# A change to a kernel

A Trainium2 kernel in raw Bass. Each change is traced through the code before it is run; then its result is given, and at the end why.

## The inputs

From the reference program:

~~~python
D_MODEL = 1024
BATCH = 1
SEQ = 256
DEPTH = 2
EPS = 1e-6
CHUNK = 128
RET_HEADS = 4
RET_DK = 256
RET_DV = 512
RET_QK = RET_HEADS * RET_DK
RET_V = RET_HEADS * RET_DV
ROPE_BASE = 10000.0
SSD_INNER = 2 * D_MODEL
SSD_HEADDIM = 64
SSD_HEADS = SSD_INNER // SSD_HEADDIM
SSD_GROUPS = 4
SSD_HPG = SSD_HEADS // SSD_GROUPS
SSD_STATE = 128
SSD_CONV = 4
SSD_BC = SSD_GROUPS * SSD_STATE
SSD_CONV_CH = SSD_INNER + 2 * SSD_BC
D_FF = -(-8 * D_MODEL // (3 * 256)) * 256
IN_SIZES = (RET_QK, RET_QK, RET_V, RET_V, SSD_INNER, SSD_CONV_CH, SSD_HEADS, D_MODEL, D_MODEL)
D_IN = sum(IN_SIZES)
GRID_W = 64
CTX_LEN = 256
N_HEADS = 8
Q_LORA = 256
KV_LORA = 128
QK_NOPE = 64
QK_ROPE = 32
V_HEAD = 64
ATT_WIDTH = N_HEADS * V_HEAD
ATT_SCALE = (QK_NOPE + QK_ROPE) ** -0.5
Q_BLOCK = 128
FOURIER_WIDTH = 256
POOL_WINDOWS = (2, 4, 8, 16)
POOL_GROUP = 64
POOL_WIDTH = POOL_GROUP * len(POOL_WINDOWS)
N_BRANCH = 3
PEER_HEADS = 8
N_KEYS = 128
N_EXPERTS = N_KEYS * N_KEYS
def setup_inputs(seed=0):
    out = dict(first_inputs(seed))
    for name, value in second_inputs(seed + 1).items():
        if name != "x":
            out[name + "_2"] = value
    return out
def setup_inputs(seed=0):
    import zlib
    import numpy as np
    out = dict(_drawn_inputs(seed))
    spreads = {}
    factors = {'d_skip': 4.579,
     'ssd_norm_w': 3.056,
     'ctx_2': 3.904,
     'b_mod_2': 3.782,
     'norm1_g_2': 6.611,
     'norm2_g_2': 35.968,
     'b_gate_2': 8.0,
     'q_norm_g_2': 8.0,
     'kv_norm_g_2': 8.0,
     'pool_scale_2': 8.0,
     'final_g_2': 8.335}
    for name, (base, spread) in spreads.items():
        noise = np.random.default_rng([zlib.crc32(name.encode()), seed]).standard_normal(out[name].shape)
        drawn = base * np.exp(spread * noise) if base else spread * noise
        out[name] = __import__('jax').numpy.asarray(drawn.astype(out[name].dtype))
    for name, factor in factors.items():
        out[name] = (out[name] * factor).astype(out[name].dtype)
    return out
~~~

## The kernel

This version passes the check below. Parts that the changes do not touch are left out, as marked.

~~~python
from contextlib import ExitStack
from itertools import chain, cycle
import concourse.bass as bass
from concourse import mybir
import numpy as np
P = 128
EPS = 1e-6
F32 = mybir.dt.float32
U32 = mybir.dt.uint32
ALU = mybir.AluOpType
ACT = mybir.ActivationFunctionType
AX = mybir.AxisListType
# ... lines 13 to 22 left out
def by2(ap):
    return ap.rearrange("p (a n) -> p a n", a=2)
class Arena:
    def __init__(self, base, start, size):
        self.base, self.start, self.size, self.at = base, start, size, 0
    def get(self, n, shape=None, parts=P):
        assert self.at + n <= self.size, (self.at, n, self.size)
        o = self.start + self.at
        self.at += n
        ap = self.base[0:parts, o:o + n]
        if shape is not None and len(shape) == 2:
            ap = ap.rearrange("p (a b) -> p a b", a=shape[0])
        elif shape is not None and len(shape) == 3:
            ap = ap.rearrange("p (a b c) -> p a b c", a=shape[0], b=shape[1])
        return ap
# ... lines 38 to 43 left out
        self.slot, self.ap, self.before = slot, slot.ap, slot.freed
# ... lines 45 to 48 left out
    def free(self, token):
        self.slot.freed = token
class Ring:
    def __init__(self, slots):
        self.slots, self.at = slots, 0
    def take(self):
        s = self.slots[self.at % len(self.slots)]
        self.at += 1
        return Turn(s)
# ... lines 58 to 60 left out
class Use:
    def __init__(self, bank, full=True):
        self.ap = bank.ap
        self.before = (bank.free_sem, bank.frees) if bank.frees else None
        bank.frees += 1
        self.free = (bank.free_sem, bank.frees)
        if full:
            bank.fulls += 1
            self.full = (bank.full_sem, bank.fulls)
class Banks:
    def __init__(self, banks):
        self.banks, self.at = banks, 0
    def take(self, full=True):
        b = self.banks[self.at % len(self.banks)]
        self.at += 1
        return Use(b, full)
class Rstd:
    def __init__(self, sm, n, at, mul, add, before, ss, var, done):
        self.sm, self.n, self.at, self.mul, self.add = sm, n, at, mul, add
        self.before, self.ss, self.var, self.done = before, ss, var, done
PACES = (0.8, 1.8, 1.5, 0.85, 0.46, 0.76)
A_SIZE = 27648
BIG_N = 53208
SIDE = 8300
class Plan:
    def __init__(self, nc, t, out, ctx):
        self.nc, self.t, self.out, self.ctx = nc, t, out, ctx
        self.items, self.sems, self.counts = [], {}, {}
        self.mods = nc.dram_tensor("mods", [2, 2, 6, 1024], F32, kind="Internal").ap()
        self.big = ctx.enter_context(nc.sbuf_tensor("big", [P, BIG_N], F32))
        aps = [ctx.enter_context(nc.psum_tensor(f"bank{i}", [P, 512], F32))[:, :] for i in range(8)]
        self.bank = [Bank(a, self.sem(f"full{i}"), self.sem(f"free{i}")) for i, a in enumerate(aps)]
        whole = Arena(self.big, 0, BIG_N)
# ... lines 94 to 99 left out
        self.rows = whole.get(192, (2, 96))
        self.mcols = whole.get(192, (4, 48))
        self.gcols = whole.get(64, (8, 8))
        self.X = whole.get(2048, (2, 1024))
# ... lines 104 to 127 left out
    def tick(self, name, by=1):
        self.counts[name] = self.counts.get(name, 0) + by
        return (self.sem(name), self.counts[name])
    def put(self, kind, **args):
        self.items.append((kind, args))
    def load(self, ring, src, n):
        w = ring.take()
        w.dst, w.src = w.ap[:, 0:n], src
        return w
    def rstd_of(self, sm, at, mul, add):
        key = "a" if sm is self.small else "b"
        r = Rstd(sm, 1, at, mul, add, self.stat_end.get(key), self.tick("squares_done"), self.tick("var_done"),
                 self.tick("rstd_done"))
        self.stat_end[key] = r.var
        return r
    def rstd(self, sm, n, mul, add, apart=False):
        key = "a" if sm is self.small else "b"
        before, rs = self.stat_end.get(key), []
        for at in range(n if apart else 1):
# ... lines 147 to 150 left out
    def order(self):
        t = self.t
        rings = [Banks(self.bank[i:i + 2]) for i in (0, 2, 4, 6)]
        self.pa, self.py, self.pa2, self.pb = rings
        self.px, self.ps = Banks(self.bank[0:6]), Banks(self.bank[6:8])
        self.put("consts")
        ar = Arena(self.big, self.A0, BIG_N - self.A0)
        self.wx = [Slot(ar.get(2048), self.sem(f"wx{i}")) for i in range(5)]
# ... lines 159 to 188 left out
                yield step
    def x_stream(self, ar):
        yield from self.first_block()
        yield "alone"
# ... lines 193 to 198 stand in the diff
                                   [side.get(2048) for _ in range(3 if l else 4)], side if l else None)
    def context_stream(self):
        ar = Arena(self.big, self.B0, BIG_N - self.B0)
        few = [Slot(ar.get(2048), self.sem(f"wb{i}")) for i in range(2)]
        mark = ar.at
        yield from self.modulation(self.pb, few, ar)
        ar.at = mark
# ... lines 206 to 210 left out
    def context_keys(self):
        ar = Arena(self.big, BIG_N - SIDE, SIDE)
        hT = ar.get(2048, (8, 256))
        mark = ar.at
        h = ar.get(2048, (2, 1024))
        hT_ok = yield from self.modulate(self.ps, self.smallb, self.C, 1, 1, 0, h, hT, self.side_ok)
        ar.at = mark
        self.ctx_kv_ok = yield from self.apart_keys_values(self.ps, Ring(self.wx), self.smallb, ar, 1, hT, hT_ok,
                                                           self.KC, self.VC)
    def first_block(self):
        put, tick, t = self.put, self.tick, self.t
        sm, X = self.small, self.X
        ar = Arena(self.big, self.A0, A_SIZE)
        hT = ar.get(2048, (8, 256))
        wr = Ring([Slot(ar.get(2048), self.sem(f"wa{i}")) for i in range(3)])
        mem = [ar.get(2048) for _ in range(2)]
        tok1, tok2 = [Ring([Slot(by2(m[:, 1024 * i:1024 * i + 1024])) for i in range(2)]) for m in mem]
        wt = [Slot(m, self.sem(f"wt{i}")) for i, m in enumerate(mem)]
        area = ar.get(6144, (24, 256))
        qk, YT = area[:, 16:24, :], area[:, 0:16, :]
        MT = ar.get(2048, (8, 256))
# ... lines 232 to 240 left out
        early, late = [m.rearrange("p a b -> p (a b)")[:, 0:2048].rearrange("p (t d) -> p t d", t=2) for m in (area, MT)]
        self.x_ok = self.x_ok0 = tick("d_x", 16)
        def stats(tt, hn):
            r = self.rstd_of(sm, tt, 1.0 / 1024, EPS)
            put("row_stats", src=X[:, tt, :], dump=hn[:, tt, :], r=r, ready=self.x_ok if tt else self.x_ok0)
            return r
        def scaled(tt, hn, r):
            done = tick("rows_scaled")
            put("row_scale", src=X[:, tt, :], dst=hn[:, tt, :], by=sm[:, 8 + tt:9 + tt], r=r, done=done)
            return done
# ... lines 251 to 258 left out
        for tt in range(2):
            hT_ok = turn(tt, early, None if tt else rs[0], hs[tt], self.col[0, "nmix"])
            yield 1.5
        for l in range(2):
# ... lines 263 to 272 left out
            def begin(kind, w, u, ready=None):
                put(kind, ws=[w], w=w, u=u, hT=hT, ready=ready)
# ... lines 275 to 531 left out
            def mix_out(tt, b):
                u, two = wide.take(), ws[2 * b:2 * b + 2]
                put("mix_out", ws=[] if tt else two, two=two, u=u, MT=MT, tt=tt, ready=None if tt + b else self.mt_ok,
                    X=X[:, tt, 512 * b:512 * b + 512])
# ... lines 536 to 604 left out
        self.x_ok0 = full_rows(0, r0)
        self.first_r = stats(0, late)
        put("ffn_add", us=us[2:4], X=X[:, 1, :])
        self.x_ok = us[3].free
        self.x_ok = full_rows(1, stats(1, late))
        yield 10
    def modulation(self, banks, few, ar):
        put, tick, t = self.put, self.tick, self.t
        c2, c3 = ar.get(16), ar.get(16)
        bm = Ring([Slot(ar.get(512), self.sem(f"d_bm{i}")) for i in range(2)])
        wr = Ring([Slot(ap, self.sem(f"wm{i}")) for i, ap in enumerate([w.ap for w in few] + [ar.get(2048) for _ in range(5)])])
# ... lines 616 to 662 left out
        self.c_ok, self.b_free = u.free, [u.free]
        put("mods_stored", ready=self.mods_ok)
    def mix_phase(self, banks, wr, sm, ar, l, X, vec, rope_on):
        hT = ar.get(2048, (8, 256))
# ... lines 667 to 671 left out
        mark = ar.at
        h = ar.get(2048, (2, 1024))
        hT_ok = yield from self.modulate(banks, sm, X, l, vec, 0, h, hT)
        ar.at = mark
        yield from self.mixer(banks, wr, sm, ar, l, hT, hT_ok, X, vec, rope_on, cs)
    c_ok = first_r = None
    def modulate(self, banks, sm, X, l, vec, which, h, hT, room=None):
        put, tick = self.put, self.tick
        r0, self.first_r = (None, self.first_r) if vec else (self.first_r, None)
        rs = [r0 or self.rstd_of(sm, 0, 1.0 / 1024, EPS), self.rstd_of(sm, 1, 1.0 / 1024, EPS)]
        ready = self.c_ok if vec else self.x_ok
        for tt in range(1 if r0 else 0, 2):
            put("row_stats", src=X[:, tt, :], dump=h[:, tt, :], r=rs[tt], ready=ready, room=room)
        yield 3
        done = [tick("rows_scaled"), tick("rows_scaled_v")]
# ... lines 687 to 689 left out
        gain, shift = self.gcols[:, 4 * l + 2 * vec + which // 3, :], self.mcols[:, 2 * l + vec, 8 * which:8 * which + 8]
        for tt in range(2):
# ... lines 692 to 702 left out
        put, tick, t = self.put, self.tick, self.t
        gb, sc, sh = memory
# ... lines 705 to 709 left out
        full = (self.sem(lane), self.counts[lane])
        def rows(turned):
            put("mod_gain", gb=gb, sc=sc, loaded=full)
            yield 1.3
            for tt in range(2):
                done = tick("mod_rows")
                put("mod_row", h=h[:, tt, :], gain=sc, sh=sh, ready=turned, done=done)
                yield 2.5
            return done
# ... lines 719 to 722 left out
        args = dict(wt=wt, hT=hT, ready=ready, n=n, u=u, tmp=tmp, r=r, scaled=[self.tick("lowrank_rows"), u.free])
# ... lines 724 to 730 left out
        parts = [banks.take() for _ in range(2)]
        args = dict(n=n, tmp=tmp, dst=dst, gcols=gcols, parts=parts, scaled=scaled)
# ... lines 733 to 735 left out
        put, tick, t = self.put, self.tick, self.t
# ... lines 737 to 765 left out
        put, tick, t = self.put, self.tick, self.t
# ... lines 767 to 786 left out
        for at in range(0, 6, 2):
# ... lines 788 to 797 left out
    def mixer(self, banks, wr, sm, ar, l, hT, hT_ok, X, vec, rope_on, cs):
        put, tick, t = self.put, self.tick, self.t
# ... lines 800 to 804 left out
        early = rope_on
# ... lines 806 to 815 left out
        mark = ar.at
# ... lines 817 to 850 left out
        Q = ar.get(2048, (8, 256), parts=96)
# ... lines 852 to 860 left out
        got = {}
# ... lines 862 to 870 left out
        turned = low["parts"][1].free
# ... lines 872 to 916 left out
        if wide:
            yield from self.beside(fill, 11, attend(), 18)
        else:
            yield from attend()
        if not wide or l == 0:
            ar.at = mark
        if not wide:
            if not early:
# ... lines 925 to 933 stand in the diff
            for b in range(3):
                if wide:
                    sgs.append(got["gate", c, b])
                else:
                    sgs.append(gate(b, c, Turn(sg_slots[b])))
# ... lines 939 to 943 left out
            mixed = tick("mixed")
            put("mix", ws=[w], us=us, srcs=((attT, 0, 4), (fT, 4, 2), (pyT, 6, 2)), sgs=sgs, ty=ty,
                MT=MT[:, 2 * c:2 * c + 2, :], done=mixed, ready=[got["aT"], got["f_ok"], got["py_ok"]] if c == 0 else [])
# ... lines 947 to 952 stand in the diff
            done = tick("token_mixed")
# ... lines 954 to 963 stand in the diff
        ar = kept or ar
        SC1 = ar.get(2048, (8, 256))
        rk = dict(cand=ar.get(256, (16, 16)), oh=ar.get(512, (32, 16)), sv=ar.get(32, (2, 16)), si=ar.get(32, (2, 16)),
                  sf=ar.get(32, (2, 16)), tp=ar.get(16).bitcast(U32), ab=ar.get(32, (2, 16)), ia=ar.get(32, (2, 16)),
                  iot=iot, iot_ok=iot_ok, l=l)
        ix_ok, gates_ok, ended = [[None] * 8 for _ in range(2)], {}, {}
        def rank(tt, h, sc, sc_ok, held=None):
            for p in range(2):
                put("rank_keys", src=sc[:, p, :], vals=rk["sv"][:, p, :], idx=rk["si"].bitcast(U32)[:, p, :],
                    ready=sc_ok if p == 0 else None)
                yield 1.8
            put("rank_pairs", tv=tvs[tt][:, h, :], rk=rk)
            yield 2.6
            ix_ok[tt][h] = tick("index_done")
            put("rank_index", rk=rk, dst=[e[:, tt, 16 * h:16 * h + 16] for e in eix], done=ix_ok[tt][h])
            if held:
                held.free(ix_ok[tt][h])
            yield 4.2
        def gates(tt, g):
# ... lines 983 to 990 left out
        scores = []
        asked = []
        def query(i, w=None):
            ws = [] if w else [self.load(wr, t["wpq"][l, i], 2048)]
            w, u, qt = w or ws[0], b2.take(), qts.take()
            w.free(u.full)
            put("peer_q", ws=ws, w=w, u=u, hT=hT, ready=hT_ok if i == 0 else None)
            asked.append((u, qt))
            ended["hT"] = u.full
        def score(i):
            u, qt = asked[i]
            v, sc = b2.take(), SC0.take()
            qt.free(v.full)
# ... lines 1004 to 1018 stand in the diff
            first = ranks(tiles=(0,))
            for i in range(9):
                if i < 8:
                    query(i)
                    yield 7
                    score(i)
# ... lines 1025 to 1031 stand in the diff
        h2 = ar.get(2048, (2, 1024))
        act, gat = ar.get(256, (2, 128)), ar.get(256, (2, 128))
        eix = [ar.get(256, (2, 128)).bitcast(U32) for _ in range(indices)]
        iot = ar.get(16)
        gl = ar.get(128 if vec else 32)
        iot_ok = tick("d_iota_c" if vec else "d_iota_x", 16)
        put("load_iota_c" if vec else "load_iota", dst=iot, done=iot_ok, before=[ready])
        mark = ar.at
        hT = ar.get(2048, (8, 256))
        keys = ar.get(2048, (16, 128))
        keys_ok = tick("d_keys_c" if vec else "d_keys_x", 16)
        put("load_keys_c" if vec else "load_keys", dst=keys, src=t["keys"][l], done=keys_ok, before=[ready])
        hT_ok = yield from self.modulate(banks, sm, X, l, vec, 3, h2, hT)
        return ar, mark, h2, act, gat, eix, gl, hT, hT_ok, keys, dict(keys=keys, keys_ok=keys_ok, iot=iot, iot_ok=iot_ok)
    def peer_c(self, banks, wr, sm, start, size, gslots, l, X):
        put, tick, t = self.put, self.tick, self.t
        got = yield from self.peer_queries(banks, sm, start, size, l, X, 1, self.c_ok, 2)
        ar, mark, h2, act, gat, eix, gl, hT, hT_ok, keys, rest = got
        m3 = ar.at
        kept = Arena(self.big, start + size - 3248, 3248)
        rows = self.modulated_rows(l, 1, 3, "norm2", h2, [ar.get(1024) for _ in range(3)], self.b_free)
        rows_ok = yield from rows(hT_ok)
        ar.at = m3
# ... lines 1055 to 1061 stand in the diff
        m5, m5_ok = wr.slots[wr.at % 2], tick("d_m5_c", 16)
        put("load_row", dst=m5.ap[:, 0:1024], src=self.mods[l, 1, 5:6, :].to_broadcast([P, 1024]), done=m5_ok, before=[m5.freed])
        assert ar.at <= size - 3248
        ar.at = mark
        free = []
# ... lines 1067 to 1070 left out
        second = ranks(tiles=(1,))
# ... lines 1072 to 1076 left out
        for n, (kind, tt, k) in enumerate(steps):
# ... lines 1078 to 1106 left out
            yield 1.5
        end = tick("peer_added")
        put("peer_add", m5=m5.ap[:, 0:1024], loaded=m5_ok, acc=h2, X=X, done=end)
        self.c_ok, self.b_free = end, [end]
# ... lines 1111 to 1147 stand in the diff
            put("load_row", dst=fw, src=t["fnorm"][1].to_broadcast([P, 1024]), done=fw_ok, before=[self.x_ok])
        by_pe = [[Use(banks.banks[2 * tt + i]) for i in range(2)] for tt in range(2)]
        pairs, free = [], []
        def more(ap, freed=None):
            s = Slot(ap, self.sem(f"pair{len(pairs)}"))
            s.count, s.freed = self.pair_counts.get(len(pairs), 0), freed
            pairs.append(s)
# ... lines 1155 to 1162 stand in the diff
            more(w.ap, w.freed)
            lent.append((w, pairs[-1]))
        lend(self.wx[3])
        lend(self.wx[4])
        for ap in places[-2:]:
            more(ap, rows_ok)
# ... lines 1169 to 1186 left out
        def rows_up(tt, rows, args):
            ok = tick("act_done")
# ... lines 1189 to 1212 left out
        at = 0
        for n, (tt, k) in enumerate(steps):
# ... lines 1215 to 1257 left out
def group(pe, o, pairs):
    n = len(pairs)
    for i, (a, b) in enumerate(pairs):
        last = pe.matmul(o, a, b, start=(i == 0), stop=(i == n - 1))
    return last
def tokens_first(pe, u, wt, hT, n=256, tiles=(0, 1)):
    o = by2(u.ap[:, 0:2 * n])
    for tt in tiles:
        last = group(pe, o[:, tt, :], [(hT[:, k, tt * P:tt * P + P], wt[:, k, 0:n]) for k in range(hT.shape[1])])
    return last
def channels_first(pe, u, wt, hT, blocks=(0, 1)):
    o = by2(u.ap)
    for i in blocks:
        last = group(pe, o[:, i, :], [(wt[:, k, i * P:i * P + P], hT[:, k, :]) for k in range(hT.shape[1])])
    return last
def turned(u, n):
    return u.ap[:, 0:n * P].rearrange("p (n t) -> p n t", n=n)
def tensor_program(pe, p):
    ident, umask, ones = p.ident, p.umask, p.ones
    def opened(u):
        if u.before:
            pe.wait_ge(*u.before)
    def k8(w):
        return w.dst.rearrange("p (k n) -> p k n", k=8)
# ... lines 1282 to 1290 left out
        for _ in range(n):
            pe.matmul(u.ap[:, 0:256], ident, p.masks, start=True, stop=True)
    def row_turn(src, us, ready, r=None, **_):
# ... lines 1294 to 1306 left out
        tokens_first(pe, u, k8(ws[0]), hT, n=32).then_inc(u.full[0], 1)
# ... lines 1308 to 1333 left out
        tokens_first(pe, u, k8(w), hT, tiles=(0,))
    def tokens_ended(w, u, hT):
        tokens_first(pe, u, k8(w), hT, tiles=(1,)).then_inc(u.full[0], 1)
# ... lines 1337 to 1342 left out
        for tt, u in enumerate(us):
# ... lines 1344 to 1355 left out
        for h, d, ok, y in ys:
# ... lines 1357 to 1397 left out
        wk = w.dst.rearrange("p (k n) -> p k n", k=16)
        opened(u)
        for ok in ready:
# ... lines 1401 to 1405 left out
        wk = w.dst.rearrange("p (k n) -> p k n", k=16)
        for ok in ready:
# ... lines 1408 to 1425 left out
        wk = by2(w.dst)
# ... lines 1427 to 1440 left out
        for i, (w, done) in enumerate(zip(three, dones)):
# ... lines 1442 to 1469 left out
    def col_turn(h, us, done, r=None, **_):
# ... lines 1471 to 1481 left out
        for ok in ready or ():
            pe.wait_ge(*ok)
        pe.wait_ge(*ws[0].full)
        tokens_first(pe, u, wt, hT, n=n).then_inc(u.full[0], 1)
    def low_turn(n, tmp, parts, scaled, **_):
        for tt, v in enumerate(parts):
# ... lines 1488 to 1509 left out
        for tt, u in enumerate(vu):
# ... lines 1511 to 1525 left out
    def att_score(q, pairs, h, u, ready, **_):
        opened(u)
        for ok in ready:
            pe.wait_ge(*ok)
# ... lines 1530 to 1545 left out
    def fourier(ws, u, ua, uf, hT, zfT, AB, **_):
# ... lines 1547 to 1551 left out
        for tt, v in enumerate(ua):
            opened(v)
            group(pe, v.ap, [(zfT[:, k, tt * P:tt * P + P], FC[:, k, :]) for k in range(2)]).then_inc(v.full[0], 1)
# ... lines 1555 to 1580 left out
    def token_gate(ws, u, hT, **_):
        channel_chunk(u, ws[0], hT)
    def mix(ws, us, srcs, ready, **_):
        wk = k8(ws[0])
        for ok in ready:
            pe.wait_ge(*ok)
        pe.wait_ge(*ws[0].full)
        for u, (src, k0, n) in zip(us, srcs):
            o = by2(u.ap)
            opened(u)
            for m in range(2):
                last = group(pe, o[:, m, :], [(wk[:, k0 + k, m * P:m * P + P], src[:, k, :]) for k in range(n)])
            last.then_inc(u.full[0], 1)
    def token_out(ws, u, MT, ready, **_):
# ... lines 1595 to 1600 stand in the diff
        channel_chunk(u, w, hT)
    def peer_scores(u, qt, keys, i, ready, keys_ok, **_):
        o = by2(u.ap)
        opened(u)
        if keys_ok:
            pe.wait_ge(*keys_ok)
        pe.wait_ge(*ready)
        for tt in range(2):
# ... lines 1609 to 1612 left out
    def up_pe(row, full, d, diag, us, k, done, **_):
# ... lines 1614 to 1623 left out
    kinds = dict(consts=consts, row_turn=row_turn, dt=dt, dt_sums=dt_sums, channels_begun=channels_begun,
                 tokens_begun=tokens_begun, branch_begun=branch_begun, conv_in=conv_in, gate_in=gate_in,
                 xs_turn=xs_turn, group_mask=group_mask, heads=heads, heads_end=heads_end, group_turn=group_turn,
                 v_in=v_in, rope_in=rope_in, scores=scores, score_v=score_v, head_turn=group_turn,
                 branch_gate=branch_gate, branch_out=branch_out, mix_out=mix_out, ffn_in=ffn_in, ffn_begun=ffn_begun, ffn_second=ffn_second,
# ... lines 1629 to 1635 stand in the diff
def vector_program(v, p):
    step_sem = p.sem("vector_step")
    steps = [0]
    def step(inst):
# ... lines 1640 to 1664 left out
    def row_stats(r, **_):
# ... lines 1666 to 1726 left out
        v.scalar_tensor_tensor(conv["dst"], h, 1.0, c, ALU.add, ALU.mult).then_inc(conv["done"][0], 1)
# ... lines 1728 to 1732 left out
        v.scalar_tensor_tensor(gate["dst"], gate["h"].ap, 1.0, by2(u.ap), ALU.add, ALU.mult).then_inc(u.free[0], 1)
# ... lines 1734 to 1755 left out
        for tt in range(2):
# ... lines 1757 to 1790 left out
        for tt, u in enumerate(yp):
# ... lines 1792 to 1798 left out
        to = c.ap[:, 0:256] if c else MT
# ... lines 1800 to 1842 left out
        for ok in ready:
# ... lines 1844 to 1855 left out
        src = turned(u, 4).rearrange("p b (j r) -> p r j b", j=4)[:, 0:2]
# ... lines 1857 to 1868 left out
    def row_scale_v(src, dst, by, r, done):
        v.wait_ge(*r.done)
        v.tensor_scalar(dst, src, by, None, ALU.mult).then_inc(done[0], 1)
    def col_turn_out(us, dst, gain, shift, cols_ok, **_):
        u = us[1]
        v.wait_ge(*cols_ok)
# ... lines 1875 to 1880 left out
    def low_turn_out(n, dst, gcols, parts, **_):
        for tt, u in enumerate(parts):
            v.wait_ge(*u.full)
            v.tensor_tensor(dst[:, :, tt * P:tt * P + P], turned(u, n // P), bc(gcols, P), ALU.mult).then_inc(u.free[0], 1)
# ... lines 1885 to 1903 left out
    def q_up(Q, u2, cs, rt, done, **_):
# ... lines 1905 to 1908 left out
    def load_cs(done, **_):
        v.wait_ge(*done)
    def att_score(nk, u, sm, c, rc, peak, before, **_):
# ... lines 1912 to 1919 left out
    def fourier(ua, AB, **_):
# ... lines 1921 to 1928 left out
    def mix(us, sgs, ty, MT, done, **_):
        for b, (u, (s, s_ok)) in enumerate(zip(us, sgs)):
# ... lines 1931 to 1933 left out
            v.scalar_tensor_tensor(ty if b else MT, s.ap, 1.0, by2(u.ap), ALU.add, ALU.mult).then_inc(u.free[0], 1)
# ... lines 1935 to 1937 left out
            if b == 2:
                v.tensor_tensor(MT, MT, ty, ALU.add).then_inc(done[0], 1)
                v.wait_ge(*done)
    def token_out(u, ty, m2, m2_ok, X, done, **_):
        if m2_ok:
            v.wait_ge(*m2_ok)
        v.wait_ge(*u.full)
        v.scalar_tensor_tensor(ty, by2(u.ap), 0.5, bcm(m2, 2), ALU.mult, ALU.mult).then_inc(u.free[0], 1)
# ... lines 1946 to 1951 stand in the diff
        step(v.max_index(idx[:, 0:8], vals[:, 0:8], src))
        settled()
        step(v.match_replace(src, vals[:, 0:8], src, -3.0e38))
# ... lines 1955 to 1969 left out
    def rank_index(rk, dst, done):
        ab, ia, oh, sf, iot = rk["ab"], rk["ia"], rk["oh"], rk["sf"], rk["iot"]
# ... lines 1972 to 1979 left out
        v.wait_ge(*rk["iot_ok"])
# ... lines 1981 to 2001 left out
    def gates(g3, tv, low, **_):
# ... lines 2003 to 2015 left out
    def gelu(at, u, ag, gat, cubed, **_):
# ... lines 2017 to 2034 left out
    def gelu_all_end(at, u, gat, tanh, done):
# ... lines 2036 to 2038 left out
        v.tensor_tensor(at, u, gat, ALU.mult).then_inc(done[0], 1)
# ... lines 2040 to 2044 left out
    def up(s, by, at, first, ready, chain, done):
        v.wait_ge(*ready)
        v.wait_ge(*s.full)
        if first:
            v.wait_ge(p.sem("rows_read"), rows_read[0])
            v.tensor_scalar(at, s.ap, by, None, ALU.mult).then_inc(done[0], 1)
        else:
            v.wait_ge(*chain)
            v.scalar_tensor_tensor(at, s.ap, by, at, ALU.mult, ALU.add).then_inc(done[0], 1)
# ... lines 2054 to 2076 left out
    def final(X, by, fw, r, loaded, normed, **_):
        v.wait_ge(*loaded)
        v.wait_ge(*r.done)
        v.scalar_tensor_tensor(X, X, by, fw, ALU.mult, ALU.mult).then_inc(normed[0], 1)
    kinds = dict(consts=consts, block_consts=block_consts, row_stats=row_stats, row_turn=row_turn, dt=dt, dt_sums=dt_sums,
                 conv_in=conv_in, conv_end=conv_end, gate_in=gate_in, group_mask=group_mask, heads=heads, group_gate=group_gate, group_stats=group_stats,
                 group_turn=group_turn, rope_in=rope_in, scores=scores, score_v=score_v, head_gate=head_gate,
# ... lines 2084 to 2090 stand in the diff
    for kind, args in p.items:
        if kind in kinds:
            kinds[kind](**args)
def scalar_program(s, p):
# ... lines 2095 to 2105 left out
    def row_stats(src, dump, r, ready, room=None):
        for ok in (ready, room):
            if ok:
                s.wait_ge(*ok)
        squares(r, [src], [dump])
    def row_scale(src, dst, by, r, done, ready=None):
# ... lines 2112 to 2115 left out
        s.activation(dst, src, ACT.Copy, scale=by).then_inc(done[0], 1)
# ... lines 2117 to 2141 left out
    def xs_turn(us, dst, before, **_):
        if before:
            s.wait_ge(*before)
        for u, d in zip(us, dst):
            s.wait_ge(*u.full)
            s.copy(d, turned(u, 2)).then_inc(u.free[0], 1)
# ... lines 2148 to 2181 left out
    def branch_gate(u, s=None, **_):
# ... lines 2183 to 2186 left out
        e.activation(sc.ap, by2(u.ap), ACT.Tanh, scale=0.5).then_inc(u.free[0], 1)
# ... lines 2188 to 2197 left out
    def col_turn_out(us, dst, gain, shift, cols_ok, **_):
        u = us[0]
        s.wait_ge(*cols_ok)
# ... lines 2201 to 2207 left out
    def low_rank_scale(n, u, tmp, r, scaled, **_):
# ... lines 2209 to 2211 left out
        for tt in range(2):
            s.activation(tmp[:, tt, :], o[:, tt, :], ACT.Copy, scale=r.sm[:, 8 + tt:9 + tt]).then_inc(scaled[tt][0], 1)
    def key_rope_out(u, K, **_):
        s.wait_ge(*u.full)
        s.copy(K[64:96, :, :], bcm(u.ap[64:96, 0:256], 8)).then_inc(u.free[0], 1)
    def key_roped(K, rt, turned, done, **_):
        s.wait_ge(*turned)
        s.copy(K[64:96, :, :], bcm(rt[64:96, 0, :], 8)).then_inc(done[0], 1)
    def kv_up(K, ku, at, **_):
        for j, u in enumerate(ku, at):
            s.wait_ge(*u.full)
            s.copy(K[0:64, 2 * j:2 * j + 2, :], by2(u.ap[0:64, :])).then_inc(u.free[0], 1)
    def q_up(Q, u, **_):
        s.wait_ge(*u.full)
        s.copy(Q, by2(u.ap[0:96, :])).then_inc(u.free[0], 1)
# ... lines 2227 to 2230 left out
    def att_turn(dst, u, **_):
        s.wait_ge(*u.full)
        s.copy(dst, turned(u, 4)).then_inc(u.free[0], 1)
    def att_turnp(nk, u, pt, **_):
# ... lines 2235 to 2237 left out
        s.copy(pt.ap[:, 0:nk, :], turned(u, nk)).then_inc(u.free[0], 1)
    def att_score(nk, u, p, sm, c, peak, **_):
# ... lines 2240 to 2244 left out
    def fourier(u, uf, zfT, fT, **_):
        s.wait_ge(*u.full)
        s.copy(zfT, by2(u.ap)).then_inc(u.free[0], 1)
        s.wait_ge(*uf.full)
        s.copy(fT, by2(uf.ap)).then_inc(uf.free[0], 1)
    def pool(u, zp, **_):
        s.wait_ge(*u.full)
        s.copy(zp, by2(u.ap)).then_inc(u.free[0], 1)
    def token_gate(u, bias, s=None, **_):
        sc = s
        if sc.before:
            e.wait_ge(*sc.before)
        e.wait_ge(*u.full)
        for m in range(2):
            last = e.activation(sc.ap[:, m, :], by2(u.ap)[:, m, :], ACT.Tanh, scale=0.5, bias=bias[m])
        last.then_inc(u.free[0], 1)
    def peer_q_out(u, qt, **_):
        if qt.before:
# ... lines 2263 to 2268 stand in the diff
        s.wait_ge(*u.full)
        s.copy(sc.ap.rearrange("p a b -> p (a b)"), u.ap[:, 0:256])
        s.copy(SC1[:, i, :], u.ap[:, 256:512]).then_inc(u.free[0], 1)
    def gates(g3, low, exp, **_):
        s.wait_ge(*low)
        s.activation(g3, g3, ACT.Exp).then_inc(exp[0], 1)
    def gelu(u, cubed, tanh, **_):
# ... lines 2276 to 2280 left out
    def up_pe(d, by, ready, diag, **_):
# ... lines 2282 to 2284 left out
        s.activation(d.ap, p.ident, ACT.Copy, scale=by).then_inc(diag[0], 1)
    e = s
    kinds = dict(consts=consts, row_stats=row_stats, row_scale=row_scale, dt=dt, conv_in=conv_in, conv_end=conv_end, gate_in=gate_in,
                 xs_turn=xs_turn, heads=heads, group_stats=group_stats, v_in=v_in, score_v=score_v, head_turn=head_turn,
# ... lines 2289 to 2295 stand in the diff
            kinds[kind](**args)
def gpsimd_program(g, p):
    def consts():
# ... lines 2299 to 2314 left out
    def mod_load(gb, sc, sh, srcs, loaded, before):
        for ok in before:
            g.wait_ge(*ok)
        for dst, src in zip((gb, sh, sc), srcs):
            g.dma_start(dst, src).then_inc(loaded[0], 16)
    def load_iota(dst, done, before):
        g.wait_ge(*before[0])
        g.dma_start(dst, p.t["iota16"]).then_inc(done[0], 16)
    def load_keys(dst, src, done, before):
# ... lines 2324 to 2331 left out
def sync_program(q, p):
# ... lines 2333 to 2355 left out
    def mods_stored(ready):
        for ok in ready:
            q.wait_ge(*ok)
    def mod_load(gb, sc, sh, srcs, loaded, before):
        for ok in before:
            q.wait_ge(*ok)
# ... lines 2362 to 2442 left out
def chunks(w, n=256):
    L, K, N = w.shape
# ... lines 2445 to 2524 left out
~~~

## The check

Each version is built for the chip and then run in the instruction-level simulator with its race detector on. The run must end, and the outputs must be finite and agree with the reference within bounds. A version can fail by a data race, a semaphore race, a deadlock, NaN or inf, wrong values, a read of memory that it has not written, or a refusal by the build. The simulator fills memory that was never written with NaN and refuses most reads of bytes that still belong to an earlier tile. The race detector takes semaphore waits and drains, with what follows from them, as order. Queue order serves between TensorE's matmuls and transposes, except in the row-tile case below; on another engine it does not order a compute instruction's write after an earlier compute instruction's read, whatever the distance. It also counts as data races, when nothing orders them, two engines on one PSUM bank and 32-partition quadrant, reads included; two matmuls from different row tiles of one tiling mode into one bank and quadrant; and two Pool instructions in which different Q7 cores both read or both write the same 16 partitions, the cores being counted from each operand's start partition. A wait on an engine's compute instruction covers its earlier compute instructions. Most reads of SBUF or PSUM bytes last written under another tensor's name are refused, padding included.

## Change 1, to the kernel above

~~~diff
--- before.py
+++ after.py
@@ -193,6 +193,7 @@
         for l in range(2):
             ar.at = self.xmark
             yield from self.mix_phase(self.px, Ring(self.wx), self.small, ar, l, self.X, 0, True)
+            self.wx = self.wx[4:] + self.wx[:4]
             side = Arena(self.big, BIG_N - SIDE, SIDE)
             yield from self.peer_x(self.px, self.small, self.A0 + self.xmark, BIG_N - self.A0 - self.xmark - SIDE, l,
                                    self.X, iter(()) if l else self.context_keys(),
@@ -925,9 +926,11 @@
                 zfT, AB, fT, zp, poT, pyT = mixed_buffers()
                 yield from spectral()
             sg_slots = [Slot(ar.get(512, (2, 256))) for _ in range(3)]
-        ty = ar.get(512, (2, 256))
-        MT = ar.get(2048, (8, 256))
-        m2 = ar.get(1024)
+        room = ar
+        if not vec:
+            room = Arena(self.big, BIG_N - SIDE, SIDE)
+            room.at = 4096
+        MT, m2, ty = room.get(2048, (8, 256)), room.get(1024), room.get(512, (2, 256))
         mixed = None
         for c in range(4):
             sgs = []
@@ -947,6 +950,10 @@
             yield
         m2_ok = tick("d_m2_c" if vec else "d_m2_x", 16)
         put("load_row", dst=m2, src=self.mods[l, vec, 2:3, :].to_broadcast([P, 1024]), done=m2_ok, before=[got["aT"]])
+        if not vec:
+            assert wr.at % 5 == 0 and wr.slots == self.wx, wr.at
+            self.mixed, self.tile_out = mixed, self.tiles_out(banks, wr, l, X, MT, m2, m2_ok, ty, mixed)
+            return
         for i in range(4):
             w, u = self.load(wr, t["wout"][l, i], 2048), banks.take()
             w.free(u.full)
@@ -954,10 +961,25 @@
             put("token_out", ws=[w], u=u, MT=MT, ready=None if i else mixed, ty=ty, m2=m2[:, 256 * i:256 * i + 256],
                 m2_ok=None if i else m2_ok, X=X[:, :, 256 * i:256 * i + 256], done=done)
             yield
-        if vec:
-            self.c_ok, self.b_free = done, [done]
-        else:
-            self.x_ok = done
+        self.c_ok, self.b_free = done, [done]
+    def tiles_out(self, banks, wr, l, X, MT, m2, m2_ok, ty, mixed):
+        put = self.put
+        ws = [self.load(wr, self.t["wout"][l, i], 2048) for i in range(4)]
+        put("prefetch", ws=ws)
+        def begin(tt, b):
+            u = Use(banks.banks[2 * tt + b])
+            two = ws[2 * b:2 * b + 2]
+            put("tile_begun", w=two[0], u=u, MT=MT, tt=tt, ready=None if tt + b else mixed)
+            def end():
+                done = self.tick("token_mixed")
+                put("tile_out", w=two[1], u=u, MT=MT, tt=tt, ty=ty.rearrange("p a b -> p (a b)"), m2=m2[:, 512 * b:512 * b + 512],
+                    m2_ok=None if tt + b else m2_ok, X=X[:, tt, 512 * b:512 * b + 512], done=done)
+                if tt:
+                    for w in two:
+                        w.free(u.full)
+                return done
+            return end
+        return begin
     def routing(self, ar, b2, wr, sm, l, vec, hT, hT_ok, keys, keys_ok, iot, iot_ok, tvs, gat, eix, qts, GH, kept=None):
         put, tick, t = self.put, self.tick, self.t
         SC0 = Ring([Slot(ar.get(256, (2, 128))) for _ in range(3 if GH == 8 else 8)])
@@ -1004,15 +1026,34 @@
             put("peer_q_out", u=u, qt=qt)
             put("peer_scores", u=v, qt=qt, keys=keys, i=i, ready=u.free, keys_ok=keys_ok if i == 0 else None)
             put("peer_scores_out", u=v, i=i, sc=sc, SC1=SC1)
-            scores.append((sc, v.free))
+            scores.append((sc, [v.free, v.free]))
             ended["keys"] = v.full
+        def query_tile(tt, w, keys_ok):
+            u, qt = b2.take(), qts.take()
+            if not tt:
+                asked.append(None)
+            put("peer_q_tile", w=w, u=u, hT=hT[:, :, tt * P:tt * P + P], ready=hT_ok[tt])
+            if tt:
+                w.free(u.full)
+            def score_tile():
+                v, sc = b2.take(), scores[0][0] if tt else SC0.take()
+                qt.free(v.full)
+                put("peer_q_tile_out", u=u, qt=qt)
+                put("peer_scores_tile", u=v, qt=qt, keys=keys, ready=u.free, keys_ok=None if tt else keys_ok)
+                put("peer_scores_tile_out", u=v, before=None if tt else sc.before,
+                    dst=SC1[:, 0, :] if tt else sc.ap.rearrange("p a b -> p (a b)"))
+                if tt:
+                    scores[0][1].append(v.free)
+                else:
+                    scores.append((sc, [v.free]))
+            return score_tile
         def ranks(asking=None, tiles=(0, 1)):
             for tt in tiles:
                 for h in range(8):
                     while asking and len(scores) <= h:
                         next(asking)
                     sc, ok = scores[h]
-                    yield from rank(tt, h, by2(SC1[:, h, :]) if tt else sc.ap, ok, None if tt else sc)
+                    yield from rank(tt, h, by2(SC1[:, h, :]) if tt else sc.ap, ok[tt], None if tt else sc)
                     if (h + 1) % GH == 0:
                         yield from gates(tt, h // GH)
         def route():
@@ -1025,7 +1066,7 @@
                 for _ in range(4 if i else 0):
                     yield next(first)
             yield from first
-        return route, query, score, ranks, ix_ok, gates_ok, ended
+        return route, query, score, ranks, ix_ok, gates_ok, ended, query_tile
     def peer_queries(self, banks, sm, start, size, l, X, vec, ready, indices):
         put, tick, t = self.put, self.tick, self.t
         ar = Arena(self.big, start, size)
@@ -1055,7 +1096,7 @@
         qts = Ring([Slot(ar.get(512, (2, 256)))])
         qts.slots[0].freed = rows_ok
         tvs = [kept.get(128, (8, 16)) for _ in range(2)]
-        route, _, _, ranks, ix_ok, gates_ok, _ = self.routing(ar, banks, wr, sm, l, 1, hT, hT_ok, tvs=tvs, gat=gat, eix=eix,
+        route, _, _, ranks, ix_ok, gates_ok, _, _ = self.routing(ar, banks, wr, sm, l, 1, hT, hT_ok, tvs=tvs, gat=gat, eix=eix,
                                                               qts=qts, GH=8, kept=kept, **rest)
         yield from route()
         yield "pace", PACES[3]
@@ -1111,37 +1152,84 @@
     def peer_x(self, banks, sm, start, size, l, X, side, spare, last):
         put, tick, t = self.put, self.tick, self.t
         wr = Ring(self.wx[:3])
-        early = [self.load(wr, t["wpq"][l, i], 2048) for i in range(3)]
+        early = [self.load(wr, t["wpq"][l, 0], 2048)]
         put("prefetch", ws=early)
-        got = yield from self.peer_queries(banks, sm, start, size, l, X, 0, self.x_ok, 1)
-        ar, mark, h2, act, gat, eix, gl, hT, hT_ok, keys, rest = got
-        eix = eix[0]
+        ar = Arena(self.big, start, size)
+        h2 = ar.get(2048, (2, 1024))
+        act, gat, eix = ar.get(256, (2, 128)), ar.get(256, (2, 128)), ar.get(256, (2, 128)).bitcast(U32)
+        iot, gl = ar.get(16), ar.get(32)
+        hT = ar.get(2048, (8, 256))
+        keys = ar.get(2048, (16, 128))
+        iot_ok, keys_ok = tick("d_iota_x", 16), tick("d_keys_x", 16)
+        put("load_keys", dst=keys, src=t["keys"][l], done=keys_ok, before=[self.mixed])
+        put("load_iota", dst=iot, done=iot_ok, before=[self.mixed])
         ag = ar.get(32)
         both = ar.get(1024)
         qts = Ring([Slot(both[:, 512 * i:512 * i + 512].rearrange("p (a n) -> p a n", a=2)) for i in range(2)])
         tvs = [ar.get(128, (8, 16)) for _ in range(2)]
-        parts = self.routing(ar, Banks(banks.banks[4:6]), wr, sm, l, 0, hT, hT_ok, tvs=tvs, gat=gat, eix=[eix], qts=qts, GH=1, **rest)
-        _, query, score, ranks, ix_ok, gates_ok, ended = parts
+        hT_ok = []
+        parts = self.routing(ar, Banks(banks.banks[4:6]), wr, sm, l, 0, hT, hT_ok, keys=keys, keys_ok=None, iot=iot, iot_ok=iot_ok,
+                             tvs=tvs, gat=gat, eix=[eix], qts=qts, GH=1)
+        _, query, score, ranks, ix_ok, gates_ok, ended, query_tile = parts
         yield "alone"
         dgs = Ring([Slot(ar.get(128)) for _ in range(5)])
         places = [ar.get(2048) for _ in range((ar.size - ar.at) // 2048)]
+        gain, shift = self.gcols[:, 4 * l + 1, :], self.mcols[:, 2 * l, 24:32]
+        def stats(tt, ready):
+            r = self.rstd_of(sm, tt, 1.0 / 1024, EPS)
+            put("row_stats", src=X[:, tt, :], dump=h2[:, tt, :], r=r, ready=ready)
+            return r
+        def scaled(tt, r, ready):
+            done = tick("rows_scaled")
+            put("row_scale", src=X[:, tt, :], dst=h2[:, tt, :], by=sm[:, 8 + tt:9 + tt], r=r, done=done, ready=ready)
+            us = [Use(banks.banks[i]) for i in range(2)]
+            return dict(h=h2[:, tt, :], us=us, dst=hT[:, :, tt * P:(tt + 1) * P], done=done, gain=gain, shift=shift,
+                        cols_ok=self.cols_ok)
+        def turned(args):
+            put("col_turn_out", **args)
+            hT_ok.append([u.free for u in args["us"]])
+        begin = self.tile_out
+        begin(0, 0)()
+        x_ok0 = begin(0, 1)()
+        r0 = stats(0, x_ok0)
+        begin(1, 0)()
+        first = scaled(0, r0, x_ok0)
+        put("col_turn", **first)
+        turned(first)
+        end = begin(1, 1)
+        score_tile = query_tile(0, early[0], keys_ok)
+        self.x_ok = end()
+        score_tile()
+        early += [self.load(wr, t["wpq"][l, i], 2048) for i in (1, 2)]
+        put("prefetch", ws=early[1:])
         rows = self.modulated_rows(l, 0, 3, "norm2", h2, [places[-2][:, 0:1024], places[-2][:, 1024:2048], places[-1][:, 0:1024]],
                                    [self.x_ok])
         def ask():
-            for i in range(8):
+            score_tile = query_tile(1, early[0], None)
+            yield
+            score_tile()
+            yield
+            for i in range(1, 8):
                 query(i, early[i] if i < 3 else None)
                 yield
                 score(i)
                 yield
         asking = ask()
         route = ranks(asking)
-        for _ in range(3):
+        next(route)
+        second = scaled(1, stats(1, self.x_ok), self.x_ok)
+        next(route)
+        put("col_turn", **second)
+        next(route)
+        turned(second)
+        next(route)
+        for _ in range(2):
             next(asking)
-        for _ in range(6):
+        for _ in range(2):
             next(route)
-        for _ in range(7):
+        for _ in range(8):
             next(asking)
-        rows_ok = yield from rows(hT_ok)
+        rows_ok = yield from rows(hT_ok[0] + hT_ok[1])
         m5, m5_ok = both, tick("d_m5_x", 16)
         if last:
             fw, fw_ok, dump = last.get(1024), tick("d_final", 16), last.get(1024)
@@ -1155,8 +1243,8 @@
             free.append(s)
         for ap in places[:-2]:
             more(ap)
-        for ap in spare:
-            more(ap)
+        for i, ap in enumerate(spare):
+            more(ap, self.x_ok if i > 1 else None)
         brief = [] if last else pairs[-len(spare):]
         lent = []
         def lend(w):
@@ -1595,6 +1683,34 @@
         if ready:
             pe.wait_ge(*ready)
         token_chunk(u, ws[0], MT)
+    def tile_begun(w, u, MT, tt, ready, **_):
+        opened(u)
+        if ready:
+            pe.wait_ge(*ready)
+        pe.wait_ge(*w.full)
+        wk = k8(w)
+        group(pe, u.ap[:, 0:256], [(MT[:, k, tt * P:tt * P + P], wk[:, k, :]) for k in range(8)])
+    def tile_out(w, u, MT, tt, **_):
+        pe.wait_ge(*w.full)
+        wk = k8(w)
+        group(pe, u.ap[:, 256:512], [(MT[:, k, tt * P:tt * P + P], wk[:, k, :]) for k in range(8)]).then_inc(u.full[0], 1)
+    def peer_q_tile(w, u, hT, ready):
+        opened(u)
+        for ok in ready:
+            pe.wait_ge(*ok)
+        pe.wait_ge(*w.full)
+        wk = k8(w)
+        for i in range(2):
+            last = group(pe, u.ap[:, i * P:i * P + P], [(wk[:, k, i * P:i * P + P], hT[:, k, :]) for k in range(8)])
+        last.then_inc(u.full[0], 1)
+    def peer_scores_tile(u, qt, keys, ready, keys_ok):
+        opened(u)
+        if keys_ok:
+            pe.wait_ge(*keys_ok)
+        pe.wait_ge(*ready)
+        for m in range(2):
+            last = pe.matmul(u.ap[:, m * P:m * P + P], qt.ap[:, m, 0:P], keys[:, m, :], start=True, stop=True)
+        last.then_inc(u.full[0], 1)
     def peer_q(w, u, hT, ready, **_):
         for ok in ready or ():
             pe.wait_ge(*ok)
@@ -1629,7 +1745,8 @@
                  ffn_out=ffn_out, ffn_last=ffn_last, mod=mod,
                  mod_columns=mod_columns, col_turn=col_turn, low_rank=low_rank, low_turn=low_turn, key_rope=key_rope, key_roped=key_roped,
                  kv_up=kv_up, kv_up_made=kv_up, q_up=q_up, att_score=att_score, att_turnp=att_turnp, att_out=att_out, att_turn=att_turn, fourier=fourier, pool=pool,
-                 token_gate=token_gate, mix=mix, token_out=token_out, peer_q=peer_q, peer_scores=peer_scores, up_pe=up_pe)
+                 token_gate=token_gate, mix=mix, token_out=token_out, tile_begun=tile_begun, tile_out=tile_out, peer_q=peer_q,
+                 peer_q_tile=peer_q_tile, peer_scores=peer_scores, peer_scores_tile=peer_scores_tile, up_pe=up_pe)
     for kind, args in p.items:
         if kind in kinds:
             kinds[kind](**args)
@@ -1946,6 +2063,14 @@
         v.wait_ge(*u.free)
         v.tensor_tensor(X, X, ty, ALU.add).then_inc(done[0], 1)
         v.wait_ge(*done)
+    def tile_out(u, ty, m2, m2_ok, X, done, **_):
+        if m2_ok:
+            v.wait_ge(*m2_ok)
+        v.wait_ge(*u.full)
+        v.scalar_tensor_tensor(ty, u.ap, 0.5, m2, ALU.mult, ALU.mult).then_inc(u.free[0], 1)
+        v.wait_ge(*u.free)
+        v.tensor_tensor(X, X, ty, ALU.add).then_inc(done[0], 1)
+        v.wait_ge(*done)
     def best(src, vals, idx):
         step(v.max(vals[:, 0:8], src))
         settled()
@@ -2084,7 +2209,7 @@
                  branch_out=branch_out, mix_out=mix_out, ffn_in=ffn_in, ffn_add=ffn_add, full_norm=full_norm, mod_c=mod_c,
                  context_in=context_in, mod_add=mod_add, mod_gain=mod_gain, mod_row=mod_row, mod_zero=mod_zero,
                  mod_columns=mod_columns, row_scale_v=row_scale_v, col_turn_out=col_turn_out, low_rank_mid=low_rank_mid, low_turn_out=low_turn_out, key_roped=key_roped, kv_up=kv_up, kv_up_out=kv_up,
-                 q_up=q_up, load_cs=load_cs, att_score=att_score, fourier=fourier, pool=pool, mix=mix, token_out=token_out,
+                 q_up=q_up, load_cs=load_cs, att_score=att_score, fourier=fourier, pool=pool, mix=mix, token_out=token_out, tile_out=tile_out,
                  rank_keys=rank_keys, rank_pairs=rank_pairs, rank_index=rank_index, gates=gates, gates_end=gates_end,
                  gelu=gelu, gelu_end=gelu_end, gelu_all=gelu_all, gelu_all_end=gelu_all_end, down=down, up=up,
                  peer_part=peer_part, peer_add=peer_add, final=final)
@@ -2263,6 +2388,16 @@
             s.wait_ge(*qt.before)
         s.wait_ge(*u.full)
         s.copy(qt.ap, by2(u.ap) if len(qt.ap.shape) == 3 else u.ap).then_inc(u.free[0], 1)
+    def peer_q_tile_out(u, qt):
+        if qt.before:
+            s.wait_ge(*qt.before)
+        s.wait_ge(*u.full)
+        s.copy(qt.ap[:, :, 0:P], by2(u.ap[:, 0:256])).then_inc(u.free[0], 1)
+    def peer_scores_tile_out(u, before, dst):
+        if before:
+            s.wait_ge(*before)
+        s.wait_ge(*u.full)
+        s.copy(dst, u.ap[:, 0:256]).then_inc(u.free[0], 1)
     def peer_scores_out(u, i, sc, SC1, **_):
         if sc.before:
             s.wait_ge(*sc.before)
@@ -2289,7 +2424,8 @@
                  branch_gate=branch_gate, ffn_in=ffn_in, mod_c=mod_c, context_in=context_in, col_turn_out=col_turn_out,
                  low_rank_out=low_rank_out, low_rank_scale=low_rank_scale, key_rope_out=key_rope_out, key_roped=key_roped, kv_up=kv_up, kv_up_out=kv_up, q_up=q_up,
                  att_out=att_out, att_turn=att_turn, att_turnp=att_turnp, att_score=att_score, fourier=fourier, pool=pool,
-                 token_gate=token_gate, peer_q_out=peer_q_out, peer_scores_out=peer_scores_out, gates=gates, gelu=gelu,
+                 token_gate=token_gate, peer_q_out=peer_q_out, peer_scores_out=peer_scores_out, peer_q_tile_out=peer_q_tile_out,
+                 peer_scores_tile_out=peer_scores_tile_out, gates=gates, gelu=gelu,
                  gelu_all=gelu_all, up_pe=up_pe)
     for kind, args in p.items:
         if kind in kinds:
~~~

### Trace

1. Inventory, in diff order.
- `x_stream`: rotates `self.wx` by one slot after each x mix phase.
- `mixer`: `MT, m2, ty` for x move to SIDE + 4096; an assert on `wr.at` is added, and x leaves before the `token_out` loop.
- `tiles_out`: four `wout` loads, with banks 0 to 3 used per row tile and column half.
- `routing`: `query_tile`; `scores` now holds a token list; an eighth return value.
- `peer_c`: unpacks eight values.
- `peer_x`: allocates its buffers itself, loads keys and iota after `mixed`, and splits norm, turn and first query by tile. Spare pairs with i > 1 start freed by `x_ok`.
- PE: `tile_begun`, `tile_out`, `peer_q_tile`, `peer_scores_tile`. Vector: `tile_out`. Scalar: two copy functions. The kinds tables gain these names.

2. Ring slots. The assert makes `wr.at % 5 == 0`, so the `wout` loads take old slots 0, 1, 2, 3. The rotated list is old 4, 0, 1, 2, 3. `early[0]` takes old 4, not a `wout` slot. Do `early[1]` and `early[2]`, in old 0 and old 1, overwrite `wout` too soon? They are created after `begin(1, 0)()` ran `w.free(u.full)` for `ws[0:2]`, so their `before` is the bank 2 full token, after the last read. `lend(self.wx[3])` and `[4]` are old 2 and 3, freed by `end()` of (1,1). The load count that the assert tests is in omitted lines; a miscount would be a build refusal, and no printed line shows one.

3. SIDE layout. MT is 4096 to 6144, m2 6144 to 7168, ty 7168 to 7680, below 8300. Spare slots are 0, 2048, 4096 and, for l = 0, 6144. Slots 2 and 3 lie on MT and on m2/ty; `more(ap, self.x_ok if i > 1 else None)` gates both. `x_ok` is the final vector add, after its wait on PE's full token, so MT, m2 and ty are all done. For l = 1, `fw` is at 6144, loaded with `before=[self.x_ok]`, and `dump` is at 7168, handed out after `x_ok` exists.

4. Earlier owners of SIDE. Context keys run in `peer_x` of l = 0 and use this area; the l = 1 mixer consumes their keys in attention before m2 loads on `got["aT"]`, and `mix` waits for it too. At l = 0 the context arena also reaches BIG_N. `x_stream` yields "alone" before its first mix, which reads as draining the other stream, but the scheduler is left out. The mixer's own `ar` could also reach SIDE + 4096; A0 and many gets are left out, so that sum cannot be formed. This remains the open risk.

5. Keys and iota now wait on `self.mixed` rather than `x_ok`. Can they hit live mixer bytes? `mixed` is the last vector add of c = 3, after the full tokens of PE's products reading attT, fT and pyT, and after the gate reads. The survivors MT, m2, ty are in SIDE. h2, hT and keys therefore fall on dead bytes. That closes.

6. Tile output arithmetic. For b = 0, `two` is wout 0 and 1, filling columns 0:256 and 256:512; X columns 0:512 match. The second group's start flag clears bits of the bank, but the Trainium skill's PSUM page says it clears bits, not data, and group one is already complete. No group resumes after it. ty is flattened to [128, 512], m2 slice is [128, 512], u.ap is [128, 512]. One PSUM input for the vector op, output in SBUF. The factor 0.5 matches `token_out`. Between add and next ty write stands `v.wait_ge(*done)`.

7. Bank turns. Uses in program order: bank 0, bank 1, bank 2, then 0 and 1 for `first`, then 3. Each `Use` waits for the preceding free, and PE's `opened` enforces it. Bank 0 is freed by vector and then by scalar; the second increment follows PE's wait on the first, so the shared semaphore has an ordered history. `second` takes 0 and 1 again after `first`. Routing stays in banks 4 and 5.

8. Deadlock by crossed queues?
- PE: four half outputs, (1,0), `col_turn` tile 0, `tile_begun` (1,1), `peer_q_tile`, `tile_out` (1,1).
- Vector: `tile_out` (0,0), (0,1), tile 0 statistics, `tile_out` (1,0), `col_turn_out`, `tile_out` (1,1).
- Scalar: statistics 0, scale 0, `col_turn_out`, q copy, scores copy, statistics 1.

`peer_q_tile` needs both `col_turn_out` frees. The vector one stands before its `tile_out` (1,1), so it does not need the later PE work. Scalar's q copy needs only `peer_q_tile`. No cycle appears.

9. Normalisation. `x_ok0` is the increment of (0,1), after both halves of X tile 0. Gain index 4l + 1 and shift 24:32 equal `modulate` at which = 3, vec = 0. `rows_scaled` is ticked and put in one call, so counts follow scalar order. Tile 1 statistics wait `self.x_ok`, and its scale too. `first_r` was taken and cleared by the mix phase's `modulate`. The body of `col_turn` is left out; its printed signature `h, us, done, r=None, **_` accepts the dictionary.

10. Generator walk. `scores` has one entry when `ranks` starts, so the first `next(route)` emits `rank_keys` without asking. Four steps finish `rank_index`; `turned(second)` comes before `next(asking)`, so `hT_ok[1]` exists for `query_tile(1)`. The tile query appends None to `asked`, tile 1 appends nothing, hence `query(1)` lands at index 1. Total asking yields are 2 + 14 = 16, and 2 + 8 = 10 precede `rows`, equal to the old 3 + 7. Route steps are 4 + 2 = 6 as before. `scores[0][1]` gains its second token well before tile 1 is ranked.

11. Tile scores. `qt.ap[:, :, 0:P]` is [128, 2, 128], written from 256 bank columns; the matmul reads exactly these, with `keys[:, m, :]` for head 0. `keys_ok` is waited on PE in tile 0. Tile 0 goes to `sc`, tile 1 to `SC1[:, 0, :]`. Query slots alternate, each freed by its scores before reuse. `query(i)` for i ≥ 1 has no ready, but PE already waited on both tiles' hT tokens.

12. Row modulation rewrites h2 in place after `hT_ok[0] + hT_ok[1]`, four tokens covering both turns. `w.free` of `early[0]` happens at tile 1, before `query(3)` reuses that slot. This closes.

13. Weighing: nothing printed fails. The riskiest new access is MT in SIDE shared with the gather slots, closed by `more(ap, self.x_ok if i > 1 else None)`. What remains is hidden: the extent of the mixer arena against SIDE + 4096, the context stream's end, and the assert's count. A pass is forecast, with a data race as the main alternative.

Verdict before the run: it passes the check (chance of passing: 75 in 100).

### Result

The version failed with a data race.

~~~text
RaceCondition: Single-core race (core 0)
WRITE(big) without proper synchronization with prior op WRITE(big) that updates wx0 to 112, but this WRITE only waited on wx0 >= 96. Both are SDMA packets (numbered per (queue, engine) ring, over the whole run, in the order their producers registered them): prior is packets on HWDGE queue of SP (qSPDynamicHW) engines 0,1,2,3,4,5,6,7,8,9,10,11,12,13,14,15 (#324 on engine 0); current is packets on HWDGE queue of SP (qSPDynamicHW) engines 0,1,2,3,4,5,6,7,8,9,10,11,12,13,14,15 (#328 on engine 0): same ring (engine 0), but no packet from #324 up to (not including) #328 carries DMB or WB, and a bit  [cut]
Prior Instruction I-28639 :  SP DMACopy wait:S[full2]>=49 out=[dt.float32@big_set+8618:[[53208, 128], [1, 2048]]] in=[dt.float32@in_wpq_set+262144:[[2048, 128], [1, 2048]]] queue=qSPDynamicHW mode=Copy oob_is_err=True cce_op=AluOpType.bypass single_packet=False ant_dge_precooked=True  update:S[wx0]+=16
Current Instruction I-28647 :  SP DMACopy wait:S[full2]>=49 out=[dt.float32@big_set+8618:[[53208, 128], [1, 2048]]] in=[dt.float32@in_wpq_set+262144:[[2048, 128], [1, 2048]]] queue=qSPDynamicHW mode=Copy oob_is_err=True cce_op=AluOpType.bypass single_packet=False ant_dge_precooked=True  update:S[wx0]+=16
~~~

## Trying a fix

Both instructions named, I-28639 and I-28647, copy the same source, `in_wpq_set+262144` (layer 0, `wpq` chunk 1), to the same place, `big_set+8618`, under the same wait, `full2>=49`, and each adds 16 to wx0. The prior one raises wx0 to 112; the current one has waited only for 96; the message is cut after its ring test. One load is thus issued twice. `put("prefetch", ws=early)` stores the list itself, and the engine programs read it only after planning ends. By then `early += [...]`, the line that set the fault off, has extended that same list, so the first prefetch also loads chunks 1 and 2, and `put("prefetch", ws=early[1:])` loads them again. A repair can leave the stored list with one entry. Binding `early` to a new list does so, and `ask` still sees three. The other printed lists given to `put` are not extended afterwards.

~~~diff
--- before.py
+++ after.py
@@ -1201,5 +1201,5 @@
         self.x_ok = end()
         score_tile()
-        early += [self.load(wr, t["wpq"][l, i], 2048) for i in (1, 2)]
+        early = early + [self.load(wr, t["wpq"][l, i], 2048) for i in (1, 2)]
         put("prefetch", ws=early[1:])
         rows = self.modulated_rows(l, 0, 3, "norm2", h2, [places[-2][:, 0:1024], places[-2][:, 1024:2048], places[-1][:, 0:1024]],
~~~

The first prefetch keeps only chunk 0, and the second issues chunks 1 and 2 once each, so the increments of wx0 and wx1 match their slot counts again. `ask` runs after the new binding and indexes all three turns. The patch moves no buffer and adds no wait. The remaining risk is a fault hidden behind this one: the left-out extents of the mixer and context arenas against `SIDE`, or a slot reuse later in `peer_x`. A pass is more likely. Chance of passing: 77 in 100.

The patched version passed the check.

The pass bears out that the surplus `wpq` loads were the fault, and the check found no second one behind it. The code in `sync_program` that serves a `prefetch` item is left out; that it issues one DMA for each entry of the stored list is inferred from the two instructions in the message and from the pass. The patched version was not run on a chip. The patch cures the fault: the surplus copies are gone, with no wait added and no part of the change given up. Binding the two later loads to a list under another name, with `ask` reading both, would serve as well.

## Why change 1 failed

The rule broken is the message's: a write needs order after the prior write to the same bytes. The Trainium skill's DMA page agrees that one queue does not order two DMAs. Before the change one expression built all three loads and nothing extended the list. The two copies write equal bytes, but the surplus 16 lets a later wait for that slot pass before its own load has landed. A chip would likely be harmed; this was not run.

The trace in hindsight. Step 2 stopped short. It asked whether `early[1]` and `early[2]` overwrite `wout` too soon, and its answer holds: both loads carry the bank 2 full wait. But it looked only at where the load objects are created, with "They are created after `begin(1, 0)()`", and never at where their DMAs are issued. A DMA belongs to every `prefetch` item whose list holds the object, and counting issues per load gives 1, 2, 2.

Step 8 listed the PE, Vector and Scalar orders and left out the SP queue, where the duplicate would have appeared. Step 13's "nothing printed fails" is false for the same reason. The hidden risks it named instead, in the mixer arena and the context stream, are unchanged in the patched version, which passed, so they did not fail there. The space, bank and generator counts of steps 3, 7 and 10 hold on recount.

To carry over. When a change splits one deferred prefetch into two and extends its list with `+=`, check whether the recorded item holds the same list object, and count how often each load is issued when the items are replayed.
